# A change to a kernel

A Trainium2 kernel in raw Bass. Each change is traced through the code before it is run; then its result is given, and at the end why.

## The inputs

From the reference program:

~~~python
D_MODEL = 1024
BATCH = 1
SEQ = 256
DEPTH = 1
N_META = 16
CONV_WIDTH = 3
D_CONV = D_MODEL
CONV_GROUPS = 16
SB_HEAD_DIM = 64
SB_HEADS = 16
D_ATTN = SB_HEADS * SB_HEAD_DIM
N_BRANCH = 2
D_IN = 3 * D_CONV + 3 * D_ATTN + N_BRANCH * D_MODEL
D_FF = 2816
Q_BLOCK = 128
RMS_EPS = 1e-6
DEPTH_2 = 2
SSD_WIDTH = D_MODEL
SSD_HEAD_DIM = 64
SSD_HEADS = SSD_WIDTH // SSD_HEAD_DIM
SSD_GROUPS = 2
SSD_HEADS_PER_GROUP = SSD_HEADS // SSD_GROUPS
SSD_STATE = 64
SSD_CONV = 4
SSD_CHUNK = 128
SSD_CONV_DIM = SSD_WIDTH + 2 * SSD_GROUPS * SSD_STATE
GLA_HEADS = 8
GLA_VALUE_WIDTH = D_MODEL
GLA_KEY_WIDTH = D_MODEL // 2
GLA_HEAD_K = GLA_KEY_WIDTH // GLA_HEADS
GLA_HEAD_V = GLA_VALUE_WIDTH // GLA_HEADS
GLA_GATE_RANK = 16
GLA_GATE_NORMALIZER = 16.0
GLA_CHUNK = 64
EVEN_SPLITS = (SSD_WIDTH, SSD_CONV_DIM, SSD_HEADS, GLA_KEY_WIDTH, GLA_KEY_WIDTH, GLA_VALUE_WIDTH, GLA_GATE_RANK, GLA_VALUE_WIDTH)
EVEN_IN_WIDTH = sum(EVEN_SPLITS)
MOBA_HEADS = 16
MOBA_HEAD_DIM = 64
def setup_inputs(seed=0):
    out = dict(first_inputs(seed))
    for name, value in second_inputs(seed + 1).items():
        if name != "x":
            out[name + "_2"] = value
    return out
def setup_inputs(seed=0):
    import zlib
    import numpy as np
    out = dict(_drawn_inputs(seed))
    spreads = {}
    factors = {'b_gate': 7.532,
     'even_norm_2': 3.858,
     'even_conv_b_2': 6.131,
     'even_ssd_norm_2': 7.505,
     'even_gate_b_2': 5.795,
     'even_gla_norm_2': 8.0,
     'odd_norm_2': 8.0,
     'final_norm_2': 20.306,
     'even_d_skip_2': 22.345}
    for name, (base, spread) in spreads.items():
        noise = np.random.default_rng([zlib.crc32(name.encode()), seed]).standard_normal(out[name].shape)
        drawn = base * np.exp(spread * noise) if base else spread * noise
        out[name] = jnp.asarray(drawn.astype(out[name].dtype))
    for name, factor in factors.items():
        out[name] = (out[name] * factor).astype(out[name].dtype)
    return out
~~~

## The kernel

This version passes the check below. Parts that the changes do not touch are left out, as marked.

~~~python
from contextlib import ExitStack
import numpy as np
import concourse.bass as bass
from concourse import mybir
F32 = mybir.dt.float32
F32R = mybir.dt.float32r
I32 = mybir.dt.int32
ALU = mybir.AluOpType
ACT = mybir.ActivationFunctionType
AX_X = mybir.AxisListType.X
P = 128
D = 1024
KT = D // P
META = 16
L = 256
T = META + L
TA = META - 2
# ... lines 18 to 24 left out
LR_ROW = 32
SEG = ((0, 0, TA), (NA, 128, 128), (NA + T - 128, 256, 256))
ZC = NA + (T - 128) + (T - 256)
CC = 256 + 128
# ... lines 29 to 88 left out
BPC = 8
CW = BPC * P
STREAM = tiles_of_stream()
# ... lines 92 to 111 left out
RING = 4
OTHER_BANKS = {("fu", 2): (4,), ("fg", 2): (5,), ("ex", 1): (5,)}
BANK_OF, EARLIER = [], []
for _s, _i, _blocks, _n in STREAM:
# ... lines 116 to 120 left out
def build(nc, xT, params, weights, masks, gate_w2, out, scratch):
    with ExitStack() as ctx:
        def sb(name, cols, dt=F32):
            return ctx.enter_context(nc.sbuf_tensor(name, [P, cols], dt))
        sems = {}
        def S(name):
            if name not in sems:
                sems[name] = ctx.enter_context(nc.semaphore(name))
            return sems[name]
        raw = sb("raw_weights", RAW * CW)
        whi = sb("weights_hi", RING * CW, F32R)
        wlo = sb("weights_lo", RING * CW, F32R)
        xhi_t = sb("x_hi", KT * T, F32R)
        xlo_t = sb("x_lo", KT * T, F32R)
        YW = 3 * KT * NA
        yhi_t = sb("y_hi", YW, F32R)
        ylo_t = sb("y_lo", YW, F32R)
        h_t = sb("hidden", KT * T)
        prm = sb("params", NPARAM)
        msk = sb("masks", MASK_COLS)
        gw2 = sb("gate_w2", 512)
# ... lines 142 to 147 stand in the diff
        ps = ctx.enter_context(nc.psum_tensor("ps", [P, 8, 512], F32))
        def v3(ap, n):
            return ap.rearrange("p (a b) -> p a b", a=n)
        xhi, xlo, H = v3(xhi_t[:], KT), v3(xlo_t[:], KT), v3(h_t[:], KT)
        yhi = yhi_t[:].rearrange("p (s a b) -> p s a b", s=3, a=KT)
        ylo = ylo_t[:].rearrange("p (s a b) -> p s a b", s=3, a=KT)
        fhi, flo = v3(yhi_t[:, 0:FT * L], FT), v3(ylo_t[:, 0:FT * L], FT)
# ... lines 155 to 160 left out
        def mask(name):
            o, n = MASKS[name]
            return msk[:, o:o + n]
# ... lines 164 to 166 left out
        class Area:
            def __init__(self, at=0):
                self.at = at
            def __call__(self, *shape):
                n = int(np.prod(shape))
                ap = arena[:, self.at:self.at + n]
                self.at += n
                assert self.at <= ARENA, self.at
# ... lines 175 to 205 left out
        xs = A5(KT, L)
        gcs = A5(4, L)
        cb = A5(2, CC)
        tkc = v3(scans[:], 2)
        e_q = A5(2, L)
        e_k = A5(2, L)
        vb = A5(2, 2, L)
        th = A5(2, L)
        zs = A5(2, L)
        gs = A5(4, L)
# ... lines 216 to 222 left out
        qe = A10(2, 2, L)
        qg = A10(2, 2, L)
# ... lines 225 to 232 left out
        ka = A10(2, L)
        kb = A10(2, L)
        eg = A10(2, L)
        em = A10(L)
# ... lines 237 to 239 left out
        gtmp = xs[:, 4:8, :]
# ... lines 241 to 266 left out
            def sig(self, ins, name, k=1):
                ins.then_inc(S(name), k)
                self.n[name] = self.n.get(name, 0) + k
                self.last = (name, self.n[name])
                return ins
            def step(self, ins):
                return self.sig(ins, self.own)
            def settle(self):
                if self.last:
                    self.eng.wait_ge(S(self.last[0]), self.last[1])
        def need(eng, name, n):
            if n > 0:
                eng.wait_ge(S(name), n)
        freed = {}
        parts = 0
        for s_, i_, b_, n_ in STREAM:
            f = FIRST_BLOCK[s_, i_]
            for j in range(len(b_)):
                if (f + j) % BPC == BPC - 1:
                    if j == len(b_) - 1:
                        freed[(f + j) // BPC] = ("out_ready", FIRST_OUT[s_, i_] + n_)
                    elif n_ > 1:
# ... lines 289 to 299 left out
        for s_, i_, b_, n_ in STREAM:
            name = {"v": "v_scaled", "gc": "gate_raw", "ga": "gate_raw", "pc": "conv_merged", "pa": "att_merged", "wo": "mout_ready",
                    "fd": "mout_ready", "fu": "u_ready", "fg": "ffn_y", "es": "small_ready", "ez": "z_half",
                    "eg": "z_half", "ev": "v_taken", "eb": "conv_in",
                    "ec": "conv_in", "ex": "conv_in", "eo1": "eo1_taken", "eo2": "h_ready", "mo": "h_ready", "mz": "mz_half"}.get(s_, "out_taken")
            for o in range(n_):
                if name == "h_ready" and s_ == "eo2" and i_ == 0:
# ... lines 307 to 313 stand in the diff
        @block.sync
        def _(sp_):
            half = CW // 2
            cuts = (0, 2 * T, 4 * T, KT * T)
            def load_x(n):
                sp_.dma_start(h_t[:, cuts[n]:cuts[n + 1]], xT[:, cuts[n]:cuts[n + 1]]).then_inc(S(f"load_x{n}"), 16)
# ... lines 320 to 340 left out
        def _(pool):
            g = Steps(pool, "pool_step")
# ... lines 343 to 358 left out
            def ffn_low(i):
                pool.wait_ge(S("ffn_hi"), i + 1)
                g.settle()
                g.sig(nc.gpsimd.tensor_tensor(flo[:, i, :], fy[:, i % 2, :], fhi[:, i, :].bitcast(F32),
                                              ALU.subtract), "ffn_split")
# ... lines 364 to 372 left out
            for buf in (cT, scr2[:, :, 0:3], scans[:], qe, qg, sc):
                g.sig(nc.gpsimd.memset(buf, 0.0), "zeroed")
            add_squares(3 * KT, META)
            def ssd_weights(u):
                for h in (2 * u, 2 * u + 1):
                    pool.wait_ge(S("decay_exp"), h + 1)
                    g.settle()
                    g.sig(nc.gpsimd.tensor_tensor(dec[:, h % 4, :], dec[:, h % 4, :], cb[:, h // 8, :], ALU.mult),
                          "m_ready")
            def ssd_add(u):
                pool.wait_ge(S("sqy_ready"), u + 1)
                g.settle()
                g.sig(nc.gpsimd.tensor_tensor(sqacc, sqacc, sqy[:, u % 2, :], ALU.add), "sum_part")
            def gla_keys(p):
                k = p % 2
                pool.wait_ge(S("gla_exp"), p + 1)
                pool.wait_ge(S("out_taken"), K_TAKEN[p])
                need(pool, "gla_o", p - 1)
                g.settle()
# ... lines 392 to 400 stand in the diff
                    g.step(nc.gpsimd.tensor_tensor(qg[rows, k, e, :], eg[rows, k, :], e_q[rows, k, :], ALU.mult))
# ... lines 402 to 435 stand in the diff
        @block.scalar
        def _(act):
            a = Steps(act, "act_step")
            A = nc.scalar.activation
            def exp_and_ln():
                nc.scalar.preload_act_table_set("natural_log_exp_and_others")
# ... lines 442 to 455 left out
            def feed(tile):
                for _ in chunk_of(tile):
                    split_hi()
            def x_high_of(kt, gain, t0, base):
                act.wait_ge(S("h_ready"), base + kt + 1)
                a.sig(A(xhi[:, kt, t0:T], H[:, kt, t0:T], ACT.Copy, scale=pcol(gain, kt)), "x_hi")
# ... lines 462 to 650 left out
            def tap(tile, ct, dst):
                n = CONVS.index(tile)
                act.wait_ge(S("conv_in"), n + 1)
                a.sig(A(dst, scr2[:, n % 2, 0:L], ACT.Identity, scale=pcol("even_conv", ct),
                        bias=pcol("even_conv_b", ct)), "conv_tap")
# ... lines 656 to 668 left out
            def half_tanh(tile, src):
                if tile in CONVS:
                    act.wait_ge(S("xconv"), CONVS.index(tile) + 1)
                else:
                    act.wait_ge(S("z_half"), taken[FIRST_OUT[tile]][1])
                a.sig(A(th[:, HALF[tile] % 2, :], src, ACT.Tanh), "z_tanh")
# ... lines 675 to 707 left out
            feed(("ev", 0))
            half_tanh(("ex", 0), xs[:, 0, :])
            def decays(u):
                act.wait_ge(S("spread"), 16 * (u + 1))
                need(act, "y_ready", u - 1)
                for h in (2 * u, 2 * u + 1):
                    for t in range(2):
                        w_ = slice(0, L) if t == 0 else slice(L, CC)
                        a.step(A(dec[:, h % 4, w_], bc[:, h % 2, P * t:L], ACT.Relu,
                                 bias=tkc[:, t, LR_ROW + h:LR_ROW + h + 1], scale=-1.0))
                done = a.n["act_step"]
                for n, h in enumerate((2 * u, 2 * u + 1)):
                    act.wait_ge(S("act_step"), done - 2 + 2 * n)
                    a.sig(A(dec[:, h % 4, :], dec[:, h % 4, :], ACT.Exp, scale=-1.0), "decay_exp")
                if u + 1 < KT:
                    spread(u + 1)
            def take_values(p):
                need(act, "gla_o", p - 1)
                for o in range(2):
                    n = FIRST_OUT["ev", p] + o
                    act.wait_ge(S("out_ready"), n + 1)
                    a.sig(A(vb[:, p % 2, o, :], bank(BANK_OF[n])[:, 0:L], ACT.Copy, scale=rcol[:, o:o + 1]), "v_taken")
            def take_keys(p):
                act.wait_ge(S("klT_ready"), p + 1)
                need(act, "kv_ready", p - 1)
                a.sig(A(klt[:, p % 2].rearrange("p a b -> p (a b)"), bank(6)[:, 0:L], ACT.Copy), "klt_ready")
            def ssd_high(u):
                act.wait_ge(S("yz_ready"), u + 1)
                need(act, "sum_part", u - 2)
                a.sig(A(ehi[:, u, :], xs[:, u, :], ACT.Copy, scale=pcol("ssd_norm", u)), "ye_hi")
# ... lines 738 to 750 stand in the diff
                a.sig(A(osq, bank(6), ACT.Square), "gla_sq")
            def gla_rms(p):
                if p < 3:
                    exp_and_ln()
                act.wait_ge(S("gla_sums"), p + 1)
                need(act, "gla_og", 2 * p)
                a.settle()
                a.step(A(orv, bank(4), ACT.Ln, scale=1.0 / P, bias=epsb))
                a.settle()
                a.sig(A(orv, orv, ACT.Exp, scale=-0.5), "gla_rms")
            def gla_high(p):
                for h in (2 * p, 2 * p + 1):
# ... lines 763 to 811 stand in the diff
                ssd_high(u + 1)
                if p < 3:
                    tap(("ex", u + 3), u + 3, xs[:, u + 3, :])
                    feed(("eq", p + 1))
                    half_tanh(("ex", u + 3), xs[:, u + 3, :])
            exp_and_ln()
            gla_squares(3)
# ... lines 819 to 821 left out
            gla_rms(3)
            feed(("eo1", 2))
            gla_high(3)
# ... lines 825 to 836 left out
            def soft_exp(j):
                for h in (2 * j, 2 * j + 1):
                    act.wait_ge(S("m_max"), h + 1)
                    q, s_ = h % 4, mst[:, h % 4, :]
                    a.step(A(pr[:, q, 0:P], pr[:, q, 0:P], ACT.Exp, scale=-1.0, bias=s_[:, 0:1],
# ... lines 842 to 869 left out
            for i in range(KT - 1):
# ... lines 871 to 873 left out
                a.sig(A(fin[:, :, i, :], H[:, i, META:T].rearrange("p (c t) -> p c t", c=2), ACT.Copy,
                        scale=pcol("final_norm", i)), "gained")
            feed(("mo", KT - 1))
            for c in range(2):
                w_ = slice(META + P * c, META + P * c + P)
                act.wait_ge(S("h_ready"), 3 * KT + KT + c)
                a.sig(A(sq[:, KT - 1, w_], H[:, KT - 1, w_], ACT.Square), "sq_ready")
            for c in range(2):
                w_ = slice(META + P * c, META + P * c + P)
# ... lines 883 to 890 left out
        def _(dve):
            d = Steps(dve, "dve_step")
            V = nc.vector
            nxt = [0]
            TT, STT, TS = V.tensor_tensor, V.scalar_tensor_tensor, V.tensor_scalar
            def split_lo():
                c = nxt[0]
                nxt[0] += 1
                if c >= NCHUNKS:
                    return
                dve.wait_ge(S("hi_ready"), c + 1)
                s = c % RING
                d.sig(TT(wlo[:, s * CW:(s + 1) * CW], raw[:, (c % RAW) * CW:(c % RAW + 1) * CW],
                         whi[:, s * CW:(s + 1) * CW].bitcast(F32), ALU.subtract), "lo_ready")
            def feed(tile):
                for _ in chunk_of(tile):
                    split_lo()
# ... lines 908 to 920 left out
            def half_low(c, n):
                dve.wait_ge(S("hi_ready" if n else "hi_half"), c + 1)
                w_ = slice(c * CW + n * half, c * CW + n * half + half)
# ... lines 924 to 1074 left out
            def post_norm(nth, gain_post, gain_pre, base, t0):
# ... lines 1076 to 1086 left out
                def add(kt):
# ... lines 1088 to 1158 left out
            feed(("eb", 0))
# ... lines 1160 to 1163 left out
            def conv_in(tile):
                r = result(tile, 0, L)
                d.settle()
                d.sig(TT(scr2[:, CONVS.index(tile) % 2, 3:3 + L], r, rL, ALU.mult), "conv_in")
            def conv_rest(tile, ct, dst):
                n = CONVS.index(tile)
                dve.wait_ge(S("conv_tap"), n + 1)
                for j in (1, 2, 3):
                    d.settle()
                    ins = STT(out=dst, in0=scr2[:, n % 2, j:L + j], scalar=pcol("even_conv", 10 * j + ct), in1=dst,
                              op0=ALU.mult, op1=ALU.add)
                    d.sig(ins, "xconv") if j == 3 else d.step(ins)
            def z_full(tile, dst, src=None, name="dve_step", rows=slice(0, P)):
                src = dst if src is None else src
                n = HALF[tile]
                dve.wait_ge(S("z_tanh"), n + 1)
                d.sig(STT(out=dst, in0=th[rows, n % 2, :], scalar=1.0, in1=src, op0=ALU.add, op1=ALU.mult), name)
            def gate_sum():
                dve.wait_ge(S("gate_ln"), 1)
                d.sig(TT(gtmp, gtmp, grel, ALU.add), "gate_sp")
            def ssd_weights(u):
                for h in (2 * u, 2 * u + 1):
                    dve.wait_ge(S("decay_exp"), h + 1)
                    d.sig(TT(dec[:, h % 4, :], dec[:, h % 4, :], cb[:, h // 8, :], ALU.mult), "m_ready")
# ... lines 1188 to 1195 stand in the diff
            d.step(TT(scans[0:16, :], small2[0:16, :], small1[0:16, :], ALU.add))
            d.step(TS(acol[0:16, 1:2], acol[0:16, 0:1], -1.0, None, ALU.mult))
            d.settle()
            d.step(TS(small2[0:16, :], scans[0:16, :], acol[0:16, 1:2], None, ALU.mult))
            d.settle()
            d.sig(V.tensor_tensor_scan(acs[0:16, :], mask("ones")[0:16, 0:L], small2[0:16, :], 0.0, ALU.mult, ALU.add),
                  "acs_ready")
            d.settle()
            d.sig(V.tensor_copy(scans[LR_ROW:LR_ROW + 16, :], acs[0:16, :]), "scans_ready")
            feed(("ec", 0))
            conv_rest(("eb", 0), 8, bT)
            conv_in(("ex", 0))
            feed(("ex", 0))
            conv_rest(("ec", 0), 9, cvo)
            conv_in(("ex", 1))
            feed(("ex", 1))
            def take_queries(p):
                r = result(("eq", p), 0, L)
                need(dve, "gla_qk", p - 1)
                d.sig(STT(out=e_q[:, p % 2, :], in0=r, scalar=0.125, in1=rL, op0=ALU.mult, op1=ALU.mult), "out_taken")
            def take_keys(p):
                r = result(("ek", p), 0, L)
                d.sig(TT(e_k[:, p % 2, :], r, rL, ALU.mult), "out_taken")
            def z_half(tile, dst):
                r = result(tile, 0, L)
                d.settle()
                d.sig(STT(out=dst, in0=r, scalar=0.5, in1=rL, op0=ALU.mult, op1=ALU.mult), "z_half")
            def ssd_args(u):
                dve.wait_ge(S("xT_ready"), u + 1)
                d.settle()
                dtv = tkc[:, :, 2 * u:2 * u + 2].unsqueeze(3).to_broadcast([P, 2, 2, 64])
                d.sig(TT(xd.rearrange("p t (h c) -> p t h c", c=64),
                         bank(5)[:, 0:L].rearrange("p (t h c) -> p t h c", t=2, c=64), dtv, ALU.mult), "xd_ready")
            def ssd_y(u):
                dve.wait_ge(S("y_ready"), u + 1)
                d.sig(STT(out=xs[:, u, :], in0=xs[:, u, :], scalar=pcol("d_skip", u), in1=bank(5)[:, 0:L],
                          op0=ALU.mult, op1=ALU.add), "ssd_y")
            def gate_y(u):
                d.settle()
                d.sig(TT(xs[:, u, :], xs[:, u, :], zs[:, u % 2, :], ALU.mult), "yz_ready")
            def ssd_low(u):
                dve.wait_ge(S("ye_hi"), u + 1)
                d.sig(STT(out=elo[:, u, :], in0=xs[:, u, :], scalar=pcol("ssd_norm", u),
                          in1=ehi[:, u, :].bitcast(F32), op0=ALU.mult, op1=ALU.subtract), "ye_split")
            def gla_scores(p):
                dve.wait_ge(S("sc_ready"), p + 1)
                for t in range(2):
                    ins = V.copy_predicated(sc[:, t, :], mask("chunk").bitcast(I32), bank(6)[:, L * t:L * t + L])
                    d.sig(ins, "sc_taken") if t else d.step(ins)
            def gla_states(p):
                dve.wait_ge(S("kv_ready"), p + 1)
                kv = [bank((6, 4)[n % 2])[:, P * n:P * n + P] for n in range(3)]
                d.step(V.tensor_copy(st[:, 0, :], kv[0]))
                for n in (1, 2):
                    d.settle()
                    ins = STT(out=st[:, n, :], in0=st[:, n - 1, :], scalar=eg[:, p % 2, 64 * n + 63:64 * n + 64],
                              in1=kv[n], op0=ALU.mult, op1=ALU.add)
                    d.sig(ins, "st_ready") if n == 2 else d.step(ins)
            def gla_norm(p):
                dve.wait_ge(S("gla_rms"), p + 1)
                for hh in range(2):
                    w_ = slice(L * hh, L * hh + L)
                    ins = STT(out=orv[:, w_], in0=bank(6)[:, w_], scalar=pcol("gla_norm"), in1=orv[:, w_],
# ... lines 1259 to 1261 left out
                for hh in range(2):
                    g_ = gs[:, (2 * p + hh) % 4, :]
                    d.sig(TT(g_, g_, orv[:, L * hh:L * hh + L], ALU.mult), "gla_og")
            def gla_low(p):
                for h in (2 * p, 2 * p + 1):
                    dve.wait_ge(S("go_hi"), h + 1)
                    d.sig(TT(elo[:, KT + h, :], gs[:, h % 4, :], ehi[:, KT + h, :].bitcast(F32), ALU.subtract),
                          "go_split")
            take_queries(0)
            take_keys(0)
            z_full(("eb", 0), bT, name="xsilu")
            for g_ in range(2):
                r = slice(64 * g_, 64 * g_ + 64)
                z_full(("ec", 0), cT[r, g_, :], cvo[r], "xsilu" if g_ else "dve_step", r)
            feed(("eq", 0))
            feed(("ek", 0))
            conv_rest(("ex", 0), 0, xs[:, 0, :])
            for g_ in range(2):
                dve.wait_ge(S("cb_ready"), g_ + 1)
                d.sig(TT(cb[:, g_, :], bank(4 + g_)[:, 0:CC], mask("causal"), ALU.mult), "cb_taken")
# ... lines 1282 to 1291 stand in the diff
                    take_keys(p)
                    feed(("ek", p))
                    feed(("ev", p))
                    ssd_y(u)
                    z_half(("ez", u), zs[:, 0, :])
# ... lines 1297 to 1330 stand in the diff
                feed(("ez", u + 1))
                ssd_low(u)
                if p < 3:
                    z_full(("ex", u + 2), xs[:, u + 2, :], name="xsilu")
                z_half(("eg", u + 1), gs[:, (u + 1) % 4, :])
                ssd_y(u + 1)
                gla_scores(p)
                feed(("eg", u + 1))
                z_full(("ez", u + 1), zs[:, 1, :])
                gate_y(u + 1)
                z_full(("eg", u + 1), gs[:, (u + 1) % 4, :])
                ssd_low(u + 1)
                if p == 1:
                    decay_sums(1)
                if p < 3:
                    conv_in(("ex", u + 3))
                gla_states(p)
                if p < 3:
                    feed(("ex", u + 3))
                    conv_rest(("ex", u + 3), u + 3, xs[:, u + 3, :])
            def residual(stage, then):
                for i in range(KT):
                    r = result((stage, i), 0, L)
                    d.settle()
                    d.sig(TT(H[:, i, META:T], r, H[:, i, META:T], ALU.add), "h_ready")
# ... lines 1356 to 1394 left out
            def scores_max(j):
                dve.wait_ge(S("s_ready"), j + 1)
                for h in (2 * j, 2 * j + 1):
                    s_, t_ = pr[:, h % 4, :], mst[:, h % 4, :]
                    b_ = bank(4 + 2 * (j % 2) + h % 2)
                    for t in range(2):
                        w_ = slice(0, P) if t == 0 else slice(P, CC)
                        ins = V.tensor_tensor_reduce(out=s_[:, w_], in0=b_[:, w_], in1=mask("causal_neg")[:, w_],
                                                     scale=-1.0, scalar=3.0e38, op0=ALU.add, op1=ALU.min,
                                                     accum_out=t_[:, t:t + 1])
                        d.sig(ins, "m_max") if t else d.step(ins)
            def normalise(j):
# ... lines 1407 to 1411 left out
                for h in (2 * j, 2 * j + 1):
                    s_, t_ = pr[:, h % 4, :], mst[:, h % 4, :]
                    for t in range(2):
                        w_ = slice(0, P) if t == 0 else slice(P, CC)
# ... lines 1416 to 1468 left out
            for c in range(2):
                w_ = slice(META + P * c, META + P * c + P)
# ... lines 1471 to 1477 left out
        def _(pe):
# ... lines 1479 to 1485 left out
            def project(tile, hi, lo, a, b, ready=None, toks=None):
# ... lines 1487 to 1490 left out
                for j in range(0, nb, step):
                    c, kt = (f + j) // BPC, j // step
                    at = (c % RING) * CW + ((f + j) % BPC) * P
# ... lines 1494 to 1517 left out
            def project_together(tiles, hi, lo, spans, ready_hi, ready_lo, after=None):
                for tile in tiles:
                    bank_free(FIRST_OUT[tile])
                for kt in range(KT):
                    ready_hi(kt)
                    for passes in (((whi, hi), (wlo, hi)), ((whi, lo),)):
                        if len(passes) == 1:
                            ready_lo(kt)
                        for tile, (a, b) in zip(tiles, spans):
# ... lines 1527 to 1529 left out
                            at = (c % RING) * CW + kt * P
# ... lines 1531 to 1543 left out
            def post_sums(nth, base, t0):
# ... lines 1545 to 1549 left out
                for c, (b_, a0, a1) in enumerate(parts):
# ... lines 1551 to 1554 left out
                    mm(b_[:, 0:a1 - a0], ones, sq[:, KT - 1, a0:a1], start=False, stop=True).then_inc(
# ... lines 1556 to 1569 left out
            toksL = [(META, META + P), (META + P, T)]
# ... lines 1571 to 1590 left out
            def scores(p):
                pe.wait_ge(S("out_taken"), Q_TAKEN[p])
                need(pe, "loga_taken", 2 * p)
                for n, (c0, k0, t0) in enumerate(SEG):
                    for e in range(2):
                        rows = slice(64 * e, 64 * e + 64)
# ... lines 1597 to 1599 left out
            def survive(p):
                pe.wait_ge(S("neg_masks"), 2)
                c1, c2 = SEG[1][0], SEG[2][0]
                for n, part in enumerate((f_hi, f_lo)):
                    for e in range(2):
                        pe.wait_ge(S("f_lo" if n else "f_hi"), 2 * p + e + 1)
                        zb, f_ = bank(4 + e), part[:, e, :]
                        at = (4 + e) * 512 + 256 - TA
# ... lines 1608 to 1615 left out
            def attend(p):
                pe.wait_ge(S("a_ready"), 2 * p + 2)
                need(pe, "att_split", p - 1)
                for n, (c0, k0, t0) in enumerate(SEG):
                    for e in range(2):
                        rows = slice(64 * e, 64 * e + 64)
# ... lines 1622 to 1702 left out
            pe.wait_ge(S("xsilu"), 2)
# ... lines 1704 to 1709 left out
            def turn_x(u):
                pe.wait_ge(S("xsilu"), 2 + u + 1)
                need(pe, "ssd_y", u)
                for t in range(2):
                    ins = tr(bank(5)[:, P * t:P * t + P], xs[:, u, P * t:P * t + P], ident)
                ins.then_inc(S("xT_ready"), 1)
            def ssd_heads(u):
                pe.wait_ge(S("xd_ready"), u + 1)
                for h in (2 * u, 2 * u + 1):
                    pe.wait_ge(S("m_ready"), h + 1)
                    rows = slice(64 * (h % 2), 64 * (h % 2) + 64)
                    for t in range(2):
                        ins = mm(bank(5)[rows, P * t:L], xd[:, t, rows], dec[:, h % 4, (0, L)[t]:(L, CC)[t]],
                                 start=t == 0, stop=t == 1, skip_group_check=True)
                ins.then_inc(S("y_ready"), 1)
# ... lines 1725 to 1727 left out
            def turn_keys(p):
                pe.wait_ge(S("gla_kl"), p + 1)
                need(pe, "gla_on", p)
                for t in range(2):
                    ins = tr(bank(6)[:, P * t:P * t + P], kb[:, p % 2, P * t:P * t + P], ident)
                ins.then_inc(S("klT_ready"), 1)
            def gla_scores(p):
                pe.wait_ge(S("gla_qk"), p + 1)
                pe.wait_ge(S("gla_ka"), 1)
                pe.wait_ge(S("klt_ready"), p + 1)
                for t in range(2):
                    ins = mm(bank(6)[:, L * t:L * t + L], ka[:, p % 2, P * t:P * t + P],
                             qe[:, p % 2, :, P * t:P * t + P], start=True, stop=True)
                ins.then_inc(S("sc_ready"), 1)
            def gla_kv(p):
                pe.wait_ge(S("sc_taken"), p + 1)
                pe.wait_ge(S("v_taken"), 2 * p + 2)
                need(pe, "gla_rms", p)
                for n in range(3):
                    rows = slice(64 * (n % 2), 64 * (n % 2) + 64)
                    for e in range(2):
                        ins = mm(bank((6, 4)[n % 2])[64 * e:64 * e + 64, P * n:P * n + P],
                                 klt[rows, p % 2, n // 2, 64 * e:64 * e + 64], vb[rows, p % 2, n // 2, P * e:P * e + P],
                                 start=True, stop=True, skip_group_check=True)
                ins.then_inc(S("kv_ready"), 1)
            def gla_out(p):
# ... lines 1754 to 1759 left out
                for n in (1, 2, 3):
                    ins = mm(ob[:, :, 64 * n:64 * n + 64], st[:, n - 1, :], qg[:, p % 2, :, 64 * n:64 * n + 64],
                             start=False, stop=n == 3, skip_group_check=True)
                ins.then_inc(S("gla_o"), 1)
            def gla_sums(p):
                pe.wait_ge(S("gla_sq"), p + 1)
                mm(bank(4), ones, osq, start=True, stop=True).then_inc(S("gla_sums"), 1)
# ... lines 1767 to 1773 stand in the diff
                    project(("ek", p), xhi, xlo, META, T)
                    gla_out(p - 1)
                    project(("ev", p), xhi, xlo, META, T, toks=toksL)
# ... lines 1777 to 1782 stand in the diff
                if p:
                    turn_keys(p)
                else:
                    pe.wait_ge(S("cb_taken"), 2)
                    turn_x(0)
                if p < 3:
                    project(("ex", u + 2), xhi, xlo, META, T)
                if p == 0:
                    ssd_heads(0)
                project(("ez", u + 1), xhi, xlo, META, T)
                if p:
                    ssd_heads(u + 1)
# ... lines 1795 to 1809 stand in the diff
                if kt == 5:
                    gla_out(3)
            project_together([("eo1", i) for i in range(3)], ehi, elo, [(0, L)] * 3,
                             lambda kt: pe.wait_ge(S("ye_hi"), kt + 1),
                             lambda kt: pe.wait_ge(S("ye_split"), kt + 1), last_scan)
            ssd_sums()
            project(("eo1", 3), ehi, elo, 0, L)
            gla_sums(3)
# ... lines 1818 to 1826 left out
            rinv_by_token(toksL, 7).then_inc(S("rinv_T"), 1)
            for i in range(2):
                project(("mv", i), xhi, xlo, META, T, toks=toksL)
            pe.wait_ge(S("rcol3"), 1)
            MQ = [taken[FIRST_OUT["mq", p]][1] for p in range(KT)]
            def m_scores(j):
                pe.wait_ge(S("out_taken"), MQ[j])
                need(pe, "mo_ready", j - 1)
                for t in range(2):
                    for e in range(2):
                        rows = slice(64 * e, 64 * e + 64)
                        ins = mm(bank(4 + 2 * (j % 2) + e)[:, (0, P)[t]:(P, CC)[t]], mqp[rows, j % 2, P * t:P * t + P],
# ... lines 1839 to 1847 left out
            def m_attend(j):
                pe.wait_ge(S("p_taken"), 2 * j + 2)
                b_ = bank(4 + 2 * (j % 2))
                for t, (c0, c1) in enumerate(((0, L), (L, CC))):
                    for e in range(2):
                        h, rows = 2 * j + e, slice(64 * e, 64 * e + 64)
# ... lines 1854 to 1960 left out
~~~

## The check

Each version is built for the chip and then run in the instruction-level simulator with its race detector on. The run must end, and the outputs must be finite and agree with the reference within bounds. A version can fail by a data race, a semaphore race, a deadlock, NaN or inf, wrong values, a read of memory that it has not written, or a refusal by the build. The simulator fills memory that was never written with NaN and refuses most reads of bytes that still belong to an earlier tile.

## Change 1, to the kernel above

~~~diff
--- before.py
+++ after.py
@@ -142,6 +142,7 @@
         rinv = sb("rinv", T)
         rpost = sb("rinv_post", T)
         rcol = sb("rinv_by_token", 4)
+        decay_cols = sb("decay_columns", 48)[:].rearrange("p (k i c) -> p k i c", k=3, i=4)
         arena = sb("arena", ARENA)
         acol = sb("decay_rate", 2)
         scans = sb("dt_and_cumsum", 256)
@@ -307,7 +308,10 @@
                     cnt[name] = 2 * KT
                 cnt[name] = cnt.get(name, 0) + 1
                 taken[FIRST_OUT[s_, i_] + o] = (name, cnt[name])
-        HALF = {t: n for n, t in enumerate((s_, i_) for s_, i_, b_, n_ in STREAM if s_ in ("eb", "ec", "ex", "ez", "eg"))}
+        FIRST_HALF = [("eb", 0), ("ec", 0), ("ex", 0), ("ex", 1), ("ex", 2), ("ez", 0), ("eg", 0), ("ex", 3), ("ez", 1),
+                      ("eg", 1)]
+        HALF = {t: n for n, t in enumerate(FIRST_HALF + [(s_, i_) for s_, i_, b_, n_ in STREAM
+                                                         if s_ in ("ex", "ez", "eg") and (s_, i_) not in FIRST_HALF])}
         CONVS = [t for t in HALF if t[0] in ("eb", "ec", "ex")]
         K_TAKEN = [taken[FIRST_OUT["ek", p]][1] for p in range(4)]
         STORES = ((0, 0, 2), (0, 2, 5), (0, 5, KT), (1, 0, 4), (1, 4, KT))
@@ -392,9 +396,8 @@
                 g.sig(nc.gpsimd.tensor_tensor(kb[:, k, :], kb[:, k, :], e_k[:, k, :], ALU.mult), "gla_kl")
             def gla_products(p):
                 k = p % 2
-                if p:
-                    g.settle()
-                    g.step(nc.gpsimd.tensor_tensor(ka[:, k, :], ka[:, k, :], e_k[:, k, :], ALU.mult))
+                g.settle()
+                g.step(nc.gpsimd.tensor_tensor(ka[:, k, :], ka[:, k, :], e_k[:, k, :], ALU.mult))
                 for e in range(2):
                     rows = slice(64 * e, 64 * e + 64)
                     g.settle()
@@ -402,34 +405,15 @@
                     g.settle()
                     ins = nc.gpsimd.tensor_tensor(qe[rows, k, e, :], em[rows], e_q[rows, k, :], ALU.mult)
                     g.sig(ins, "gla_qk") if e else g.step(ins)
-            def gla_args(p):
-                pool.wait_ge(S("decay_sum"), 2 * (p // 2) + 2)
-                need(pool, "sc_ready", p - 1)
-                g.settle()
-                k = p % 2
-                gv = gcs[:, p, :].rearrange("p (c t) -> p c t", t=64)
-                g.step(nc.gpsimd.tensor_tensor(ka[:, k, :].rearrange("p (c t) -> p c t", t=64), gv,
-                                               gv[:, :, 32:33].to_broadcast([P, 4, 64]), ALU.subtract))
-                g.sig(nc.gpsimd.tensor_tensor(kb[:, k, :].rearrange("p (c t) -> p c t", t=64),
-                                              gv[:, :, 63:64].to_broadcast([P, 4, 64]), gv, ALU.subtract), "gla_arg")
             pool.wait_ge(S("cb_taken"), 2)
-            for p in range(4):
-                if p:
-                    ssd_weights(2 * p)
-                else:
-                    gla_args(0)
-                if p:
-                    gla_keys(p)
-                else:
-                    pool.wait_ge(S("gla_exp"), 1)
+            g.n.update(gla_qk=1, gla_kl=1, m_ready=4)
+            for p in range(1, 4):
+                ssd_weights(2 * p)
+                gla_keys(p)
                 gla_products(p)
-                if p:
-                    ssd_add(2 * p - 1)
-                    ssd_weights(2 * p + 1)
-                if p:
-                    ssd_add(2 * p)
-                if p < 3:
-                    gla_args(p + 1)
+                ssd_add(2 * p - 1)
+                ssd_weights(2 * p + 1)
+                ssd_add(2 * p)
             ssd_add(KT - 1)
             add_squares(5 * KT, META)
             add_squares(6 * KT, META)
@@ -738,13 +722,14 @@
                 a.sig(A(sqy[:, u % 2, :] if u else sqacc, xs[:, u, :], ACT.Square), "sqy_ready")
             def gla_exps(p):
                 k = p % 2
-                act.wait_ge(S("gla_arg"), p + 1)
+                act.wait_ge(S("gla_bias"), p // 2 + 1)
                 need(act, "gla_qk", p)
+                need(act, "sc_ready", p - 1)
                 need(act, "st_ready", p - 1)
-                a.step(A(em, ka[:, k, :], ACT.Exp, scale=-1.0 / 16))
-                a.step(A(kb[:, k, :], kb[:, k, :], ACT.Exp, scale=-1.0 / 16))
-                a.settle()
-                a.step(A(ka[:, k, :], ka[:, k, :], ACT.Exp, scale=1.0 / 16))
+                for n, (dst, scale) in enumerate(((kb[:, k, :], 1.0 / 16), (ka[:, k, :], 1.0 / 16), (em, -1.0 / 16))):
+                    for c in range(4):
+                        w_ = slice(64 * c, 64 * c + 64)
+                        a.step(A(dst[:, w_], gcs[:, p, w_], ACT.Exp, scale=scale, bias=decay_cols[:, n, p, c:c + 1]))
                 a.sig(A(eg[:, k, :], gcs[:, p, :], ACT.Exp, scale=-1.0 / 16), "gla_exp")
             def gla_squares(p):
                 act.wait_ge(S("gla_o"), p + 1)
@@ -763,49 +748,68 @@
                     act.wait_ge(S("gla_og"), h + 1)
                     a.sig(A(ehi[:, KT + h, :], gs[:, h % 4, :], ACT.Copy), "go_hi")
             decays(0)
-            for p in range(4):
+            take_values(0)
+            feed(("ez", 0))
+            half_tanh(("ex", 1), xs[:, 1, :])
+            feed(("eg", 0))
+            decays(1)
+            feed(("ex", 2))
+            gla_exps(0)
+            feed(("ez", 1))
+            tap(("ex", 2), 2, xs[:, 2, :])
+            take_keys(0)
+            feed(("eg", 1))
+            half_tanh(("ex", 2), xs[:, 2, :])
+            feed(("ex", 3))
+            half_tanh(("ez", 0), zs[:, 0, :])
+            act.wait_ge(S("xsilu"), 5)
+            half_tanh(("eg", 0), gs[:, 0, :])
+            decays(2)
+            tap(("ex", 3), 3, xs[:, 3, :])
+            feed(("eq", 1))
+            for p in range(1, 4):
                 u = 2 * p
-                if p:
-                    feed(("ek", p))
+                feed(("ek", p))
+                if p == 1:
+                    gla_exps(1)
+                    take_values(1)
+                    feed(("ev", 1))
+                    half_tanh(("ex", 3), xs[:, 3, :])
+                    gla_squares(0)
+                    half_tanh(("ez", 1), zs[:, 1, :])
+                    act.wait_ge(S("xsilu"), 6)
+                    half_tanh(("eg", 1), gs[:, 1, :])
+                    ssd_high(0)
+                    decays(3)
+                    ssd_high(1)
+                    gla_rms(0)
+                    feed(("ez", 2))
+                    half_tanh(("ez", 2), zs[:, 0, :])
+                else:
                     gla_squares(p - 1)
                     gla_exps(p)
                     feed(("ev", p))
-                take_values(p)
-                if p:
+                    take_values(p)
                     gla_rms(p - 1)
-                feed(("ez", u))
-                if p:
+                    feed(("ez", u))
                     half_tanh(("ez", u), zs[:, 0, :])
                     decays(u + 1)
-                    feed(("eg", u))
-                    half_tanh(("eg", u), gs[:, u % 4, :])
-                else:
-                    half_tanh(("ex", 1), xs[:, 1, :])
-                    decays(1)
-                    feed(("eg", 0))
-                    half_tanh(("ez", 0), zs[:, 0, :])
-                    gla_exps(0)
-                    half_tanh(("eg", 0), gs[:, 0, :])
-                if p:
-                    gla_high(p - 1)
-                    take_keys(p)
+                feed(("eg", u))
+                half_tanh(("eg", u), gs[:, u % 4, :])
+                gla_high(p - 1)
+                take_keys(p)
                 if p < 3:
                     feed(("ex", u + 2))
                 ssd_high(u)
                 if p < 3:
                     tap(("ex", u + 2), u + 2, xs[:, u + 2, :])
                 feed(("ez", u + 1))
-                if p == 0:
-                    take_keys(0)
                 if p < 3:
                     half_tanh(("ex", u + 2), xs[:, u + 2, :])
                 half_tanh(("ez", u + 1), zs[:, 1, :])
-                if p == 0:
-                    feed(("eg", 1))
                 if p < 3:
                     decays(u + 2)
-                if p:
-                    feed(("eg", u + 1))
+                feed(("eg", u + 1))
                 half_tanh(("eg", u + 1), gs[:, (u + 1) % 4, :])
                 if p < 3:
                     feed(("ex", u + 3))
@@ -1188,8 +1192,12 @@
             def decay_sums(n):
                 dve.wait_ge(S("gate_sp"), 1)
                 for i in (2 * n, 2 * n + 1):
-                    d.sig(V.tensor_tensor_scan(gcs[:, i, :], mask("restart"), gtmp[:, i, :], 0.0, ALU.mult, ALU.add),
-                          "decay_sum")
+                    d.step(V.tensor_tensor_scan(gcs[:, i, :], mask("restart"), gtmp[:, i, :], 0.0, ALU.mult, ALU.add))
+                d.settle()
+                at = gcs[:, 2 * n:2 * n + 2, :].rearrange("p i (c t) -> p i c t", t=64)
+                for k, (t, scale) in enumerate(((63, -1.0 / 16), (32, -1.0 / 16), (32, 1.0 / 16))):
+                    ins = TS(decay_cols[:, k, 2 * n:2 * n + 2, :], at[:, :, :, t], scale, None, ALU.mult)
+                    d.sig(ins, "gla_bias") if k == 2 else d.step(ins)
             conv_in(("eb", 0))
             conv_in(("ec", 0))
             dve.wait_ge(S("dt_ln"), 1)
@@ -1282,10 +1290,68 @@
             z_full(("ex", 0), xs[:, 0, :], name="xsilu")
             split_lo()
             conv_rest(("ex", 1), 1, xs[:, 1, :])
-            for p in range(4):
+            def first_products():
+                dve.wait_ge(S("gla_exp"), 1)
+                d.sig(TT(kb[:, 0, :], kb[:, 0, :], e_k[:, 0, :], ALU.mult), "gla_kl")
+                d.sig(TT(ka[:, 0, :], ka[:, 0, :], e_k[:, 0, :], ALU.mult), "gla_ka")
+                for e in range(2):
+                    rows = slice(64 * e, 64 * e + 64)
+                    d.step(TT(qg[rows, 0, e, :], eg[rows, 0, :], e_q[rows, 0, :], ALU.mult))
+                    ins = TT(qe[rows, 0, e, :], em[rows], e_q[rows, 0, :], ALU.mult)
+                    d.sig(ins, "gla_qk") if e else d.step(ins)
+            def gate_both(u):
+                z_full(("ez", u), zs[:, u % 2, :])
+                z_full(("eg", u), gs[:, u % 4, :])
+                gate_y(u)
+            dve.wait_ge(S("tkc_ready"), 1)
+            ssd_args(0)
+            ssd_weights(0)
+            split_lo()
+            z_full(("ex", 1), xs[:, 1, :], name="xsilu")
+            z_half(("ez", 0), zs[:, 0, :])
+            feed(("ez", 0))
+            ssd_y(0)
+            gate_sum()
+            decay_sums(0)
+            feed(("eg", 0))
+            z_half(("eg", 0), gs[:, 0, :])
+            ssd_weights(1)
+            ssd_args(1)
+            conv_in(("ex", 2))
+            feed(("ex", 2))
+            first_products()
+            z_half(("ez", 1), zs[:, 1, :])
+            feed(("ez", 1))
+            conv_rest(("ex", 2), 2, xs[:, 2, :])
+            ssd_y(1)
+            z_half(("eg", 1), gs[:, 1, :])
+            gla_scores(0)
+            z_full(("ex", 2), xs[:, 2, :], name="xsilu")
+            feed(("eg", 1))
+            conv_in(("ex", 3))
+            ssd_args(2)
+            gla_states(0)
+            feed(("ex", 3))
+            for p in range(1, 4):
                 u = 2 * p
-                if p:
-                    take_queries(p)
+                take_queries(p)
+                if p == 1:
+                    take_keys(1)
+                    gate_both(0)
+                    feed(("eq", 1))
+                    conv_rest(("ex", 3), 3, xs[:, 3, :])
+                    ssd_y(2)
+                    feed(("ek", 1))
+                    z_full(("ex", 3), xs[:, 3, :], name="xsilu")
+                    gate_both(1)
+                    feed(("ev", 1))
+                    z_half(("ez", 2), zs[:, 0, :])
+                    ssd_args(3)
+                    ssd_low(0)
+                    feed(("ez", 2))
+                    ssd_low(1)
+                    gla_norm(0)
+                else:
                     feed(("eq", p))
                     z_full(("ex", u + 1), xs[:, u + 1, :], name="xsilu")
                     ssd_args(u)
@@ -1297,34 +1363,14 @@
                     gla_norm(p - 1)
                     feed(("ez", u))
                     ssd_args(u + 1)
-                    z_half(("eg", u), gs[:, u % 4, :])
-                else:
-                    dve.wait_ge(S("tkc_ready"), 1)
-                    ssd_args(0)
-                    ssd_weights(0)
-                    split_lo()
-                    z_half(("ez", 0), zs[:, 0, :])
-                    z_full(("ex", 1), xs[:, 1, :], name="xsilu")
-                    gate_sum()
-                    decay_sums(0)
-                    ssd_y(0)
-                    ssd_weights(1)
-                    feed(("ez", 0))
-                    z_half(("eg", 0), gs[:, 0, :])
-                    ssd_args(1)
-                    dve.wait_ge(S("gla_exp"), 1)
-                    d.sig(TT(kb[:, 0, :], kb[:, 0, :], e_k[:, 0, :], ALU.mult), "gla_kl")
+                z_half(("eg", u), gs[:, u % 4, :])
                 feed(("eg", u))
-                if p == 0:
-                    d.sig(TT(ka[:, 0, :], ka[:, 0, :], e_k[:, 0, :], ALU.mult), "gla_ka")
                 z_full(("ez", u), zs[:, 0, :])
                 gate_y(u)
                 z_full(("eg", u), gs[:, u % 4, :])
-                if p:
-                    gla_low(p - 1)
+                gla_low(p - 1)
                 if p < 3:
                     conv_in(("ex", u + 2))
-                if p < 3:
                     feed(("ex", u + 2))
                     conv_rest(("ex", u + 2), u + 2, xs[:, u + 2, :])
                 z_half(("ez", u + 1), zs[:, 1, :])
@@ -1767,7 +1813,16 @@
             pe.wait_ge(S("tkc_ready"), 1)
             for p in range(4):
                 u = 2 * p
-                if p:
+                if p == 1:
+                    project(("eq", 1), xhi, xlo, META, T)
+                    gla_scores(0)
+                    project(("ek", 1), xhi, xlo, META, T)
+                    turn_x(2)
+                    gla_kv(0)
+                    project(("ev", 1), xhi, xlo, META, T, toks=toksL)
+                    ssd_heads(2)
+                    gla_out(0)
+                elif p:
                     project(("eq", p), xhi, xlo, META, T)
                     turn_x(u)
                     gla_kv(p - 1)
@@ -1777,6 +1832,8 @@
                     ssd_heads(u)
                     gla_sums(p - 1)
                 project(("ez", u), xhi, xlo, META, T)
+                if p == 1:
+                    gla_sums(0)
                 if p:
                     turn_x(u + 1)
                 project(("eg", u), xhi, xlo, META, T)
@@ -1795,15 +1852,13 @@
                 else:
                     turn_x(1)
                 project(("eg", u + 1), xhi, xlo, META, T)
-                if p == 0:
-                    turn_keys(0)
-                    ssd_heads(1)
-                else:
+                if p:
                     gla_scores(p)
                 if p < 3:
                     project(("ex", u + 3), xhi, xlo, META, T)
                 if p == 0:
-                    gla_scores(0)
+                    ssd_heads(1)
+                    turn_keys(0)
             def last_scan(kt):
                 if kt == 2:
                     gla_kv(3)
~~~

### Trace

1. Hunks in order.
- New SBUF tensor `decay_cols`, [P,3,4,4] fp32.
- `HALF` and `CONVS` take their order from `FIRST_HALF`. This sets the `th` and `scr2` slots and the counts of `z_tanh`, `conv_in`, `conv_tap` and `xconv`.
- Pool `gla_products` loses its `if p`.
- Pool `gla_args` is removed with its waits on `decay_sum` and `sc_ready`. The loop starts at p=1, and `g.n` is preset.
- ACT `gla_exps` reads `gcs` with bias `decay_cols` and waits on `gla_bias`, `gla_qk`, `sc_ready` and `st_ready`.
- ACT schedule: p=0 unrolled, p=1 special, two added `xsilu` waits.
- DVE `decay_sums` writes `decay_cols` and signals `gla_bias`.
- DVE `first_products`, `gate_both`, new order for p=0 and p=1.
- DVE loop tail merged.
- PE moves `gla_scores(0)`, `turn_x(2)`, `gla_kv(0)`, `gla_out(0)`, `gla_sums(0)`, `ssd_heads(1)` and `turn_keys(0)`.

2. Arithmetic.
- kb = exp(g/16 − g63/16), which equals the old exp(−(g63−g)/16).
- ka = exp(g/16 − g32/16) and em = exp(−g/16 + g32/16). Both equal the old forms.
- The `d.settle()` after the scans waits `dve_step` up to the second scan before TS reads `gcs`.
- `decay_cols[:,k,2n:2n+2]` is written before `gla_bias` reaches n+1, and ACT waits for p//2+1: 1 for p=0,1 and 2 for p=2,3.
- `decay_sums(1)` writes indices 2,3, disjoint from those read by `gla_exps(1)`. The bias is an fp32 [P,1] SBUF pointer, legal for an activation.

3. `th` slots. HALF gives eb0=0, ec0=1, ex0=2, ex1=3, ex2=4, ez0=5, eg0=6, ex3=7, ez1=8, eg1=9, ez2=10, eg2=11, and the slot is n%2. ACT issues the tanh calls in that order, so `z_tanh` ≥ n+1 matches. Does writer n wait for reader n−2?
- ex2 waits `xconv` 5, from `conv_rest(ex2)`, which comes after `z_full(ex0)` on DVE.
- ez0 waits `z_half` 1, issued right after `z_full(ex1)` behind a `d.settle()`.
- eg0 waits `xsilu` 5. The count runs eb, ec, ex0, ex1, ex2, so it covers `z_full(ex2)`.
- ex3 waits `xconv` 6, after `gate_both(0)`.
- ez1 overwrites slot 0, last read by `z_full(eg0)`. ACT already holds `xconv` 6, and the settles in `conv_rest(ex3)` follow that read.
- eg1 waits `xsilu` 6, which is `z_full(ex3)`.
- ez2 and eg2 wait on `z_half` 5 and 6, both after `gate_both(1)`.
All seven are covered. The `z_half` order ez0, eg0, ez1, eg1, ez2 follows the PE projection order.

4. `gate_both(u)`. `gate_y` settles on the last step, `z_full(eg)`. `dve_step` is cumulative, so the earlier `z_full(ez)` is counted too. `z_half(ez2)` writes `zs[:,0]` after `gate_y(0)`, with its own settle. CONVS keeps the order eb0, ec0, ex0 to ex3, so the `scr2` parity does not change.

5. `first_products`. It waits `gla_exp` 1, raised by the last of the 13 activations.
- `e_k[:,0]` and `e_q[:,0]` were written by `take_keys(0)` and `take_queries(0)`, many settles earlier.
- The memsets of `qe` and `qg` on Pool need a `zeroed` wait. The lines that would hold it are left out.
- `gla_exps(1)` rewrites `em` after `gla_qk` ≥ 1, raised by the last read of `em`.
- Pool's `gla_qk` for p=1 follows `gla_exp` 2, so the value 1 can only come from DVE.

6. `ssd_high(0)`, then `ssd_high(1)`. The printed wait is `need(act,"sum_part",u-2)`, which does nothing for u=1. u=0 writes `sqacc` and u=1 writes `sqy[:,1]`. Pool `ssd_add(1)` waits `sqy_ready` 2, so both writes precede it. For u=3, `sqy[:,1]` waits `sum_part` 1, which closes the reuse.

7. `dec` slots.
- `decays(2)` waits `y_ready` 1, the read of slots 0,1 by `ssd_heads(0)`.
- `decays(3)` waits `y_ready` 2.
- Pool's `m_ready` 5 follows `decay_exp` 5. It could land before DVE's increments 3 and 4, since ACT issues `decays(2)` after waiting `xsilu` 5. That value comes from `z_full(ex2)`, which DVE issues after `ssd_weights(1)`, so the count stays ordered.

8. Bank 5.
- `turn_x(2)` waits `ssd_y` 2 and `xsilu` 5.
- `ssd_args(2)` rewrites `xd` after `ssd_y(1)` waited `y_ready` 2.
- `ssd_heads(2)` waits `xd_ready` 3.
Each handover has its semaphore.

9. Bank 6. `turn_keys(0)` is followed by `take_keys(0)` (`klT_ready`), PE `gla_scores(0)` (`klt_ready`), DVE `gla_scores(0)` (`sc_ready`), `gla_kv(0)` (`sc_taken`) and `gla_states(0)`. `gla_kv(0)` also writes bank 4. `OTHER_BANKS` gives bank 5 to ex1 only, and bank 4 was released by `cb_taken` 2. `gla_sums(0)` writes bank 4 after `gla_sq` 1, which follows `gla_o` 1. The waits at the head of `gla_out` are left out.

10. `vb`. `take_values(1)` writes `vb[:,1]` and needs `gla_o` 0, so it does not wait. The slot is first used here.

11. Progress on PE for p=0 into p=1. The order is ez0, eg0, `turn_x(0)`, ex2, `ssd_heads(0)`, ez1, `turn_x(1)`, eg1, ex3, `ssd_heads(1)`, `turn_keys(0)`, eq1, `gla_scores(0)`. The old diff context places `ssd_heads(1)` after `project(eg1)`, and the change moves it after `project(ex3)`.
DVE runs `ssd_y(0)`, `feed(eg0)`, `ssd_args(1)`, `conv_in(ex2)`, `feed(ex2)`, `first_products`, `feed(ez1)`, then `ssd_y(1)`. That call waits `y_ready` 2, from `ssd_heads(1)`, so PE must finish `project(eg1)` and `project(ex3)` first. Have their weights been split by then?
- A `feed` splits chunks ahead through the counter `nxt`, and the tiles eg1, ex3, eq1 and ek1 have 8 blocks each, one chunk.
- `whi` and `wlo` have RING=4 slots, so the split can go at most 4 chunks past the one freed.
- In the passing order `conv_in(ex u+2)`, which takes a result, precedes `feed(ex u+2)`. A feed therefore refills the slot of the finished tile with a later chunk, plausibly c+4.
- With that lead, `feed(ez0)`, `feed(eg0)`, `feed(ex2)` and `feed(ez1)` supply eg1, ex3, eq1 and ek1, all before `ssd_y(1)`.
The weights are then present. The initial offset of `nxt` is left out.

12. Output banks on the same path. `project(ex3)` needs `bank_free` of an earlier output in its bank. Before `ssd_y(1)`, DVE has taken ez0, eg0, ex2 and ez1. Only eg1 is pending, and ex3 needs a second bank, which any rotation of two or more banks gives.
DVE `gla_scores(0)` then waits on PE `project(eq1)` while ex3 is still untaken. `z_half(eg1)` is done by then, so ex3 and eq1 are the only two live outputs.
`gla_states(0)` needs `project(ek1)`, `turn_x(2)` and `gla_kv(0)`. `conv_in(ex3)` has come before it, so eq1 and ek1 are live, and ek1's weights came from `feed(ez1)`. `ssd_args(2)` waits `turn_x(2)`, which sits after ek1, with the same needs.

13. ACT feeds. `feed(ex2)` and `feed(ez1)` come before `take_keys(0)`, which is the first ACT wait on `turn_keys(0)`. `tap(ex2)` needs only `conv_in` 5. At p=1, `take_values(1)` waits on `project(ev1)`. Its two chunks come from `feed(eg1)` and `feed(ex3)` on ACT and on DVE; the DVE feeds follow `z_full(ex2)`, and that needs `half_tanh(ex2)`, issued earlier. `gla_squares(0)` needs `ssd_heads(2)`, which needs Pool `ssd_weights(2)` and `decays(2)`, both earlier. No cycle forms.

14. The removed `gla_args` held the WAR wait `sc_ready` p−1 for `ka`, and it reappears in `gla_exps`. `kb[:,k]` was read by `turn_keys(p−2)`, which precedes that same `sc_ready` increment on PE.

15. Weighing. No fault appears in the printed lines. The riskiest new accesses are the `th` overwrites at eg0 and eg1, closed by `act.wait_ge(S("xsilu"), 5)` and `act.wait_ge(S("xsilu"), 6)`. The remaining exposure is the feed lead and the bank rotation, whose lines are left out, where a deadlock would be the likeliest failure. The forecast is a pass.

Verdict before the run: it passes the check (chance of passing: 62 in 100).

### Result

The version passed the check. It also gave the right result on a Trainium2 chip.

## Why change 1 passed

A near version failed with a data race:

~~~text
RaceCondition: Serialization hazard (Pool instruction with Q7 core 0 reading SBUF partitions 64-79 then Pool instruction with Q7 core 4 reading SBUF partitions 64-79): the earlier instruction is Pool instruction #79 and engine Pool is only synchronized with Pool instructions through #78 when the current instruction issues; two Q7 cores both reading, or both writing, the same 16 SBUF partitions at the same time can corrupt data and hang the Pool engine (seen on trn2 hardware). Make the Pool engine wait for the earlier instruction's completion before it issues the current one.
Earlier instruction:
[cut]
~~~

From that version to this one:

~~~diff
--- before.py
+++ after.py
@@ -407,4 +407,5 @@
                     g.sig(ins, "gla_qk") if e else g.step(ins)
             pool.wait_ge(S("cb_taken"), 2)
+            g.n.update(gla_qk=1, gla_kl=1, m_ready=4)
             for p in range(1, 4):
                 ssd_weights(2 * p)
~~~

The change moves the p=0 products from Pool to DVE, so the first `gla_qk` increment comes from `first_products`. The exposed place is Pool's own bookkeeping. `sig` computes `self.n[name] = self.n.get(name, 0) + k` and stores that as `self.last`; `settle` waits for that value. The rule comes from this code: a settle holds only if the engine's count includes the increments that other engines make before its own.

`g.n.update(gla_qk=1, gla_kl=1, m_ready=4)` adds DVE's share: one `gla_qk`, one `gla_kl`, and four `m_ready` from `ssd_weights(0)` and `ssd_weights(1)`. Without it, Pool's first `m_ready` records 1 while the semaphore already stands at 4 or more, so the `g.settle()` before the next instruction passes at once. `gla_kl` and `gla_qk` record 1 instead of 2.

The near version's message shows that one-instruction lag: synchronized through #78, earlier instruction #79. The pair is cut. It is likely the last `qe` product of `gla_products(1)`, whose operands start at partition 64, followed by `ssd_add(1)` over all 128 partitions; that would fit core 0 and then core 4 on partitions 64-79. The Trainium skill, "GPSIMD Engine Reference", states that consecutive Pool instructions are no barrier between Q7 cores. It warns of read-after-write. The near version on a chip: not run.

The trace in hindsight. The trace reached the pass without the deciding line. Step 1 notes "`g.n` is preset" and never tests it against `settle`. Steps 5 and 7 order the DVE and Pool increments for PE and ACT waits only. Step 15 names the `th` waits as riskiest, while the shown fault lies in Pool's settles.

These details of the trace are wrong, and none of them changes the verdict. Step 3 says "All seven are covered" but names eight overwrites. Step 7 says Pool's increment "could land before DVE's increments 3 and 4", which its own next sentence rules out through `xsilu` 5. Step 9 says `OTHER_BANKS` gives bank 5 to ex1 only, while the printed table also gives it to `("fg", 2)`. Steps 11 to 13 rested on a guessed feed lead ("plausibly c+4") and left-out bank rotation; step 5 on the left-out `zeroed` wait; step 9 on the left-out head of `gla_out`. The pass settles those for the simulator: no deadlock, no race flagged. The chip run gave the right result.

To carry over, for a settle of this kind: when a change moves some increments of a semaphore to another engine, check every helper that keeps a per-engine count and waits on it: the count must include the increments that the other engine makes before this engine's own, or the same-engine settle can pass before its last instruction completes.
